# A change to a kernel

A Trainium2 kernel in Tile. Each change is traced through the code before it is run; then its result is given, and at the end why.

## The inputs

From the reference program:

~~~python
D_MODEL = 1024
BATCH = 1
SEQ = 1024
DEPTH = 1
HEAD_DIM = 64
D_MIX = D_MODEL
A_WIDTH = D_MIX // 4
A_HEADS = A_WIDTH // HEAD_DIM
B_WIDTH = D_MIX // 2
B_HEADS = B_WIDTH // HEAD_DIM
B_KV_HEADS = B_HEADS // 4
B_GROUP = B_HEADS // B_KV_HEADS
WINDOW = 128
C_WIDTH = D_MIX // 4
C_HEADS = C_WIDTH // HEAD_DIM
CHUNK = 64
D_FF = (11 * D_MODEL) // 4
CONV_WIDTH = 3
PLE_DIM = 256
ROPE_THETA = 10000.0
EPS = 1e-6
PART_SIZES = [A_WIDTH, A_WIDTH, A_WIDTH, A_WIDTH,
              B_WIDTH, B_KV_HEADS * HEAD_DIM, B_KV_HEADS * HEAD_DIM,
              C_WIDTH, C_WIDTH, C_WIDTH, C_WIDTH]
D_IN = int(sum(PART_SIZES))
SPLITS = [int(v) for v in np.cumsum(PART_SIZES)[:-1]]
kernel_name = "hybrid_hgrn2_swa_retention_trunk"
_drawn_inputs = setup_inputs
def setup_inputs(seed: int = 0) -> dict:
    key = jax.random.key(seed)
    ks = jax.random.split(key, 20)
    nrm = lambda k, shape, scale: jax.random.normal(k, shape, jnp.float32) * scale
    x = nrm(ks[0], (BATCH, SEQ, D_MODEL), 1.0)
    p = nrm(ks[1], (DEPTH, BATCH, SEQ, PLE_DIM), 1.0)
    offset = jax.random.randint(ks[2], (BATCH, 1), 0, 4096, dtype=jnp.int32)
    positions = (offset + jnp.arange(SEQ, dtype=jnp.int32)[None, :]).astype(jnp.int32)
    return {
        "x": x,
        "p": p,
        "positions": positions,
        "attn_norm": 1.0 + nrm(ks[3], (DEPTH, D_MODEL), 0.02),
        "w_in": nrm(ks[4], (DEPTH, D_MODEL, D_IN), D_MODEL ** -0.5),
        "hgrn_lb": nrm(ks[5], (DEPTH, A_WIDTH), 0.5),
        "hgrn_gnorm": 1.0 + nrm(ks[6], (DEPTH, A_WIDTH), 0.02),
        "attn_sinks": nrm(ks[7], (DEPTH, B_HEADS), 1.0),
        "w_out": nrm(ks[8], (DEPTH, D_MIX, D_MODEL), 0.5 * D_MIX ** -0.5),
        "ffn_norm": 1.0 + nrm(ks[9], (DEPTH, D_MODEL), 0.02),
        "w_gate": nrm(ks[10], (DEPTH, D_MODEL, D_FF), D_MODEL ** -0.5),
        "w_up": nrm(ks[11], (DEPTH, D_MODEL, D_FF), D_MODEL ** -0.5),
        "conv_w": nrm(ks[12], (DEPTH, CONV_WIDTH, D_FF), CONV_WIDTH ** -0.5),
        "conv_b": nrm(ks[13], (DEPTH, D_FF), 0.02),
        "w_down": nrm(ks[14], (DEPTH, D_FF, D_MODEL), 0.5 * D_FF ** -0.5),
        "ple_norm": 1.0 + nrm(ks[15], (DEPTH, D_MODEL), 0.02),
        "w_ple_gate": nrm(ks[16], (DEPTH, D_MODEL, D_MODEL), D_MODEL ** -0.5),
        "w_ple_proj": nrm(ks[17], (DEPTH, PLE_DIM, D_MODEL), 0.5 * PLE_DIM ** -0.5),
        "final_norm": 1.0 + nrm(ks[18], (D_MODEL,), 0.02),
    }
def setup_inputs(seed=0):
    import zlib
    import numpy as np
    out = dict(_drawn_inputs(seed))
    spreads = {}
    factors = {'attn_norm': 6.364,
     'hgrn_gnorm': 8.0,
     'attn_sinks': 200.0,
     'ffn_norm': 6.621,
     'conv_b': 21.901,
     'ple_norm': 200.0,
     'final_norm': 24.334,
     'p': 3.026,
     'w_ple_gate': 4.531,
     'w_ple_proj': 3.029}
    for name, (base, spread) in spreads.items():
        noise = np.random.default_rng([zlib.crc32(name.encode()), seed]).standard_normal(out[name].shape)
        drawn = base * np.exp(spread * noise) if base else spread * noise
        out[name] = __import__('jax').numpy.asarray(drawn.astype(out[name].dtype))
    for name, factor in factors.items():
        out[name] = (out[name] * factor).astype(out[name].dtype)
    return out
~~~

## The kernel

This version passes the check below. Parts that the changes do not touch are left out, as marked.

~~~python
import functools
from contextlib import ExitStack
import numpy as np
import concourse.bass as bass
import concourse.tile as tile
from concourse import mybir
from concourse._compat import with_exitstack
F32 = mybir.dt.float32
F32R = mybir.dt.float32r
I32 = mybir.dt.int32
U8 = mybir.dt.uint8
AF = mybir.ActivationFunctionType
ALU = mybir.AluOpType
AX = mybir.AxisListType
PSUM = bass.MemoryType.PSUM
P = 128
T = 1024
D = 1024
KD = D // P
NC = T // P
NF = 22
EPS = 1e-6
# ... lines 23 to 30 stand in the diff
LATE = ("bq1", "bq2", "bq3", "cg0", "cg1")
C_G1, C_G2, C_G3, C_G4 = 0, 8, 16, 24
C_CW, C_CB, C_GN, C_LB = 32, 32 + 66, 32 + 88, 32 + 90
N_SM = 32 + 92
TWO_PI = 2.0 * np.pi
def _parts():
    parts, rest = [], TWO_PI
    for _ in range(3):
        m, e = np.frexp(rest)
        p = np.ldexp(np.round(m * 256.0), int(e) - 8)
        parts.append(float(p))
        rest -= p
    parts.append(float(np.float32(rest)))
    return parts
PI_PARTS = _parts()
MAGIC = float(1.5 * 2**23)
PI_IN = float(np.nextafter(np.float32(np.pi), np.float32(0)))
DBG = []
@with_exitstack
def trunk(ctx: ExitStack, tc: tile.TileContext, a, out, dbg):
    nc = tc.nc
    V, S, G, TE = nc.vector, nc.scalar, nc.gpsimd, nc.tensor
    cp = ctx.enter_context(tc.tile_pool(name="const", bufs=1))
    big = ctx.enter_context(tc.tile_pool(name="big", bufs=16))
    wp = ctx.enter_context(tc.tile_pool(name="wp", bufs=2))
# ... lines 56 to 59 left out
    def pg(name):
        return ps.tile([P, H2], F32, tag="g", bufs=3, name=name)
    def b1(name):
        return ps.tile([P, H2], F32, tag="b1", bufs=5, name=name)
    def half(h):
        return slice(h * H2, (h + 1) * H2)
    def chunk(c):
        return slice(c * P, (c + 1) * P)
    def split_w(raw, shape, name, e=V):
        hi = wp.tile(shape, F32R, tag="whi", bufs=2, name=f"wh_{name}")
        S.copy(hi, raw)
        lo = wp.tile(shape, F32R, tag="wlo", bufs=2, name=f"wl_{name}")
        e.tensor_tensor(out=lo, in0=raw, in1=hi.bitcast(F32), op=ALU.subtract)
        return hi, lo
    def load_w(src, nk, name, n=P, e=V):
        with tc.high_priority(offset=3000):
            raw = wp.tile([P, nk, n], F32, tag="wraw", bufs=1, name=f"wr_{name}")
            nc.sync.dma_start(raw, src)
            return split_w(raw, [P, nk, n], name, e)
    def mm3(o, wh, wl, xh, xl, first, last, on=False):
        TE.matmul(o, wh, xh, start=first, stop=False, skip_group_check=on)
        TE.matmul(o, wh, xl, start=False, stop=False, skip_group_check=on)
        TE.matmul(o, wl, xh, start=False, stop=last, skip_group_check=on)
    ident = cp.tile([P, P], F32, name="ident")
    small = cp.tile([P, N_SM], F32, name="small")
    ones = cp.tile([P, 2], F32, name="ones")
    rs1 = cp.tile([P, T], F32, tag="rs", bufs=1, name="rs1")
    G.memset(ones, 1.0)
    def col(i):
        return small[:, i:i + 1]
    def rsqrt(y, v, n, pool):
        h = pool.tile([P, n], F32, tag="rq_h", bufs=2, name="rq_h")
        t = pool.tile([P, n], F32, tag="rq_t", bufs=2, name="rq_t")
        V.tensor_scalar(out=t.bitcast(I32), in0=v.bitcast(I32), scalar1=1, scalar2=None,
                        op0=ALU.logical_shift_right)
        V.tensor_scalar(out=y.bitcast(I32), in0=t.bitcast(I32), scalar1=-1.0, scalar2=float(0x5F3759DF),
                        op0=ALU.mult, op1=ALU.add)
        V.tensor_scalar(out=h, in0=v, scalar1=-0.5, scalar2=None, op0=ALU.mult)
        for _ in range(3):
            V.tensor_tensor(out=t, in0=y, in1=y, op=ALU.mult)
            V.tensor_tensor(out=t, in0=t, in1=h, op=ALU.mult)
            V.scalar_tensor_tensor(out=y, in0=t, scalar=1.5, in1=y, op0=ALU.add, op1=ALU.mult)
    def rms_sum(acc, cols, name, rest=None):
        n = (cols.stop - cols.start) // P
        pt = b1(f"ss_{name}")
        for c in range(n):
            ac = slice(cols.start + c * P, cols.start + (c + 1) * P)
# ... lines 107 to 109 left out
        v = cp.tile([P, 8], F32, tag="rb_v", bufs=2, name=f"rb_v{name}")
        y = cp.tile([P, 8], F32, tag="rb_y", bufs=2, name=f"rb_y{name}")
        V.tensor_scalar(out=v[:, :n], in0=pt[:, :n], scalar1=1.0 / D, scalar2=EPS, op0=ALU.mult, op1=ALU.add)
        rsqrt(y[:, :n], v[:, :n], n, cp)
        return y[:, :n]
    def rms_spread(y, name):
        pb = b1(f"rb_{name}")
# ... lines 117 to 120 left out
    def rms_bc(acc, rs, cols, name, rest=None):
        y = rms_sum(acc, cols, name, rest)
        n = y.shape[-1]
        for c0 in range(0, n, 4):
            m = min(4, n - c0)
            pb = rms_spread(y[:, c0:c0 + m], name)
            if rs is None:
                return pb
            S.copy(rs[:, cols.start + c0 * P:cols.start + (c0 + m) * P], pb)
# ... lines 130 to 140 left out
    xh, xl = [], []
    acc = ap.tile([P, T], F32, tag="zq", bufs=2, name="acc1")
    first = [[(pg if n * 2 + h < 3 else b1)(f"z_{FT[n]}{h}") for h in range(2)] for n in range(NS)]
    S.copy(ones[:, 1:2], ones[:, 0:1])
    idle = ap.tile([P, H2], F32, tag="st", bufs=2, name="idle")
    V.memset(idle, 0.0)
    pt = b1("idle")
# ... lines 148 to 150 left out
    with tc.high_priority(offset=100000):
        xs = [ap.tile([P, T], F32, tag="zg", bufs=4, name=f"x{k}") for k in range(4)]
        xs += [ap.tile([P, T], F32, tag=t, bufs=1, name=f"x{4 + k}") for k, t in enumerate(("ob", "zo"))]
        both = ap.tile([P, 2, T], F32, tag="ob2", bufs=1, name="x67")
        xs += [both[:, k, :] for k in range(2)]
        for k in range(KD):
            x = xs[k]
            hi = big.tile([P, T], F32R, tag="big", name=f"xh{k}")
            lo = big.tile([P, T], F32R, tag="big", name=f"xl{k}")
            if k % 2 == 0:
                raw = ap.tile([P, 2, NS * P], F32, tag=("s0", "s1", "kt", "zt")[k // 2], bufs=1, name=f"wr_s{k}")
                nc.sync.dma_start(raw, a["w_first"][k // 2])
            for h in range(2):
                nc.sync.dma_start(x[:, half(h)], a["xT"][k][:, half(h)])
            if k % 2 == 0:
                wh, wl = split_w(raw, [P, 2, NS * P], f"s{k}")
            for h in range(2):
                S.mul(hi[:, half(h)], x[:, half(h)], col(C_G1 + k))
                V.scalar_tensor_tensor(out=lo[:, half(h)], in0=x[:, half(h)], scalar=col(C_G1 + k),
                                       in1=hi[:, half(h)].bitcast(F32), op0=ALU.mult, op1=ALU.subtract)
            if k == 0:
                S.square(acc, x)
            else:
                sq = ap.tile([P, T], F32, tag="zv", bufs=2, name=f"sq{k}")
                S.square(sq, x)
                V.tensor_tensor(out=acc, in0=acc, in1=sq, op=ALU.add)
            xh.append(hi)
            xl.append(lo)
            for n in range(NS):
                for h in range(2):
                    w = slice(n * P, n * P + P)
                    mm3(first[n][h], wh[:, k % 2, w], wl[:, k % 2, w], hi[:, half(h)], lo[:, half(h)],
                        k == 0, k == KD - 1)
# ... lines 184 to 188 left out
    G.tensor_copy(lmask, lm32)
    S.dma_start(sink, a["sinks"].to_broadcast([P, 8]))
    V.tensor_scalar(out=nsink, in0=sink, scalar1=-1.0, scalar2=None, op0=ALU.mult)
    def project(name, post):
        wh, wl = load_w(a["w_in"][FT.index(name) - NS], KD, name, e=G if name in LATE else V)
        os = [pg(f"z_{name}{h}") for h in range(2)]
        steps = [(h, k) for h in range(2) for k in range(KD)]
        if name == FT[-1]:
            steps = [(h, k) for k in range(KD) for h in range(2)]
        for n, (h, k) in enumerate(steps):
            mm3(os[h], wh[:, k, :], wl[:, k, :], xh[k][:, half(h)], xl[k][:, half(h)], k == 0, k == KD - 1)
            if n % 4 == 3 and n < 2 * KD - 1:
                yield 2.6
        post(os)
# ... lines 203 to 222 left out
    def zt(name, tag, bufs):
        return ap.tile([P, T], F32, tag=tag, bufs=bufs, name=name)
# ... lines 225 to 228 left out
    def transposed(src, name, evac):
        for h in range(2):
            pt = b1(f"{name}{h}")
            for c in range(4):
                TE.transpose(pt[:, chunk(c)], src[:, chunk(h * 4 + c)], ident)
            evac(h, pt.rearrange("p (c d) -> p c d", c=4))
    def token_major(src, name, tag, bufs):
        t = ap.tile([P, NC, P], F32, tag=tag, bufs=bufs, name=name)
        transposed(src, "t" + name, lambda h, pt: S.copy(t[:, h * 4:h * 4 + 4, :], pt))
# ... lines 238 to 244 left out
    def head_out(po, dst):
        pv = po.rearrange("p (c d) -> p c d", c=NC)
        sq = ap.tile([P, NC, 64], F32, tag="kt", bufs=1, name="hsq")
        S.square(sq, pv)
        v = ap.tile([P, NC], F32, tag="hv", bufs=2, name="hv")
        y = ap.tile([P, NC], F32, tag="hy", bufs=2, name="hy")
        V.tensor_reduce(out=v, in_=sq, axis=AX.X, op=ALU.add)
        V.tensor_scalar(out=v, in0=v, scalar1=1.0 / 64, scalar2=EPS, op0=ALU.mult, op1=ALU.add)
        rsqrt(y, v, NC, ap)
        V.tensor_tensor(out=dst.rearrange("p c (e d) -> p (c e) d", e=2), in0=pv,
                        in1=y[:, :, None].to_broadcast([P, NC, 64]), op=ALU.mult)
    def states(kt, vt, decay, name):
        st = ap.tile([P, NC, 2, 64], F32, tag="st", bufs=2, name=f"st{name}")
        for hd in range(2):
            G.memset(st[hd * 64:hd * 64 + 64, :, 1 - hd, :], 0.0)
        yield st
        for c0 in (0, 4):
            n = min(4, NC - 1 - c0)
            pu = b1(f"u{name}")
            for c in range(n):
                TE.matmul(pu[:, chunk(c)], kt[:, c0 + c, :], vt[:, c0 + c, :], start=True, stop=True)
            for c in range(c0, c0 + n):
                for hd in range(2):
                    r = slice(hd * 64, hd * 64 + 64)
# ... lines 269 to 271 left out
                    else:
                        V.scalar_tensor_tensor(out=st[r, c + 1, hd, :], in0=st[r, c, hd, :], scalar=decay(hd, c),
                                               in1=u, op0=ALU.mult, op1=ALU.add)
            yield 0.9
    def mixed(zo, sT, kt, vt, q, decay, name):
        steps = states(kt, vt, decay, name)
        st = next(steps)
        yield from steps
        for h in range(2):
            po = b1(f"po{name}{h}")
            for c in range(h * 4, h * 4 + 4):
# ... lines 283 to 285 left out
                for hd in range(2):
                    r = slice(hd * 64, hd * 64 + 64)
# ... lines 288 to 290 left out
    def split(src, gain, name, e=V, parts=1):
        hi, lo = [big.tile([P, T], F32R, tag="big", name=x + name) for x in "hl"]
        for i in range(parts):
            c = slice(i * T // parts, (i + 1) * T // parts)
            if gain is None:
                S.copy(hi[:, c], src[:, c])
                e.tensor_tensor(out=lo[:, c], in0=src[:, c], in1=hi[:, c].bitcast(F32), op=ALU.subtract)
            else:
                S.mul(hi[:, c], src[:, c], gain)
                V.scalar_tensor_tensor(out=lo[:, c], in0=src[:, c], scalar=gain, in1=hi[:, c].bitcast(F32),
                                       op0=ALU.mult, op1=ALU.subtract)
        return hi, lo
# ... lines 303 to 314 left out
    V.tensor_tensor(out=lbt, in0=small[:, C_LB:C_LB + 2], in1=small[:, C_LB:C_LB + 2], op=ALU.subtract)
    S.activation(lbt, lbt, AF.Exp)
    V.reciprocal(oml, lbt)
    V.tensor_tensor(out=lbt, in0=lbt, in1=oml, op=ALU.mult)
    V.tensor_tensor(out=lbt, in0=lbt, in1=lbt, op=ALU.subtract)
    V.tensor_scalar(out=oml, in0=lbt, scalar1=-1.0, scalar2=1.0, op0=ALU.mult, op1=ALU.add)
    def hgrn_f(j, of):
# ... lines 322 to 324 left out
        S.activation(k, f, AF.Sigmoid, scale=-1.0)
        S.activation(f, f, AF.Sigmoid)
        V.tensor_scalar(out=k, in0=k, scalar1=oml[:, j:j + 1], scalar2=None, op0=ALU.mult)
        V.tensor_scalar(out=f, in0=f, scalar1=oml[:, j:j + 1], scalar2=lbt[:, j:j + 1], op0=ALU.mult, op1=ALU.add)
        return f, k
    def hgrn_q(j, o):
        q = ap.tile([P, 2, 2, H2], F32, tag=("qs", "ob2")[j], bufs=1, name=f"q{j}")
        for hd in range(2):
            r = slice(hd * 64, hd * 64 + 64)
            G.memset(q[r, :, 1 - hd, :], 0.0)
        for h in range(2):
            for hd in range(2):
                r = slice(hd * 64, hd * 64 + 64)
                V.tensor_tensor(out=q[r, h, hd, :], in0=o[h][r], in1=rs1[r, half(h)], op=ALU.mult)
        return q
    def hgrn(j, zo, f, q, k, v):
# ... lines 341 to 344 left out
        def diagonal(h):
            for hd in range(2):
                r = slice(hd * 64, hd * 64 + 64)
                pt = b1(f"l{j}d{h}{hd}")
# ... lines 349 to 354 left out
        def level(n, h):
            m = LEVELS[n]
            keys = 64 if m == 64 else P
            pt = b1(f"l{j}{n}{h}")
# ... lines 359 to 370 left out
        for h in range(2):
            diagonal(h)
            qv = q[:, h, :, :]
            V.tensor_tensor(out=qv, in0=qv, in1=f[:, None, half(h)].to_broadcast([P, 2, H2]), op=ALU.mult)
            yield 1.75
        fm, off = f, 0
        for n, m in enumerate(LEVELS):
            nb = H2 // (2 * m)
# ... lines 379 to 395 left out
        for hd in range(2):
            r = slice(hd * 64, hd * 64 + 64)
            S.copy(qp[r].rearrange("p (h t) -> p h t", h=2), q[r, :, hd, :])
        yield from mixed(zo, sT, kt, vt, qp, lambda hd, c: fm[hd * 64:hd * 64 + 64, c:c + 1], f"a{j}")
    cosT = ap.tile([P, T], F32, name="cosT")
    sinT = ap.tile([P, T], F32, name="sinT")
    def rope_tables():
# ... lines 403 to 405 left out
        S.dma_start(pi.bitcast(I32), a["pos"].to_broadcast([P, T]))
        V.tensor_copy(ang, pi.bitcast(I32))
        yield
        V.tensor_scalar(out=ang, in0=ang, scalar1=rope[:, 0:1], scalar2=None, op0=ALU.mult)
        V.tensor_scalar(out=n, in0=ang, scalar1=float(1.0 / TWO_PI), scalar2=MAGIC, op0=ALU.mult, op1=ALU.add)
        yield
        V.tensor_scalar(out=n, in0=n, scalar1=MAGIC, scalar2=None, op0=ALU.subtract)
        for c in PI_PARTS:
            V.scalar_tensor_tensor(out=ang, in0=n, scalar=-c, in1=ang, op0=ALU.mult, op1=ALU.add)
            yield
        V.tensor_scalar(out=ang, in0=ang, scalar1=PI_IN, scalar2=-PI_IN, op0=ALU.min, op1=ALU.max)
        S.activation(sinT, ang, AF.Sin, scale=rope[:, 1:2])
        yield
        S.activation(n, ang, AF.Abs)
        V.tensor_scalar(out=n, in0=n, scalar1=-1.0, scalar2=float(np.pi / 2), op0=ALU.mult, op1=ALU.add)
# ... lines 421 to 431 left out
    def roped(o, name, tag, bufs):
# ... lines 433 to 439 left out
        (G if name in LATE else V).tensor_tensor(out=t, in0=t, in1=sinT, op=ALU.mult)
        V.tensor_tensor(out=z, in0=z, in1=t, op=ALU.add)
        return z
    def retention(j, zo, k, q, v):
# ... lines 444 to 449 left out
        for h in range(2):
            for hd in range(2):
                r = slice(hd * 64, hd * 64 + 64)
                pt = b1(f"sc{j}{h}{hd}")
# ... lines 454 to 461 left out
        V.tensor_tensor(out=qv, in0=qv, in1=qdec[:, j:j + 1, :].to_broadcast([P, NC, P]), op=ALU.mult)
# ... lines 463 to 467 left out
    def window(k, vt, heads):
        ks2, kl2 = k
        vd = ap.tile([P, NC, P], F32, tag="kt", bufs=1, name="vd")
        V.tensor_tensor(out=vd[:, :NC - 1, :], in0=vt[:, :NC - 1, :], in1=vt[:, 1:, :], op=ALU.subtract)
        todo = [(i, hd, n0) for i in range(4) for hd in range(2) for n0 in range(0, NC, 2)]
        live = {}
        def first(i, hd, n0):
# ... lines 475 to 481 left out
            pt = b1(f"sb{i}{hd}{n0}")
# ... lines 483 to 485 left out
            for n in (n0, n0 + 1):
                ks = slice((n - 1) * P, (n + 1) * P) if n else slice(0, P)
# ... lines 488 to 490 left out
            u0 = 0 if n0 else 1
            if not n0:
                V.tensor_tensor(out=sm[:, 0, :], in0=sm[:, 0, :], in1=wmask, op=ALU.add)
            V.copy_predicated(sm[:, u0:, :], lmask[:, 0:1, :].to_broadcast([P, 2 - u0, P]), pv[:, u0:, 0, :])
# ... lines 495 to 503 left out
        def second(i, hd, n0, pr):
            tp = b1(f"tb{i}{hd}{n0}")
# ... lines 506 to 512 left out
        def third(i, hd, n0, pT):
            r = slice(hd * 64, hd * 64 + 64)
            if n0 == 0:
                live["po"] = b1(f"pob{i}{hd}")
# ... lines 517 to 523 left out
            if n0 == NC - 2:
# ... lines 525 to 528 left out
                V.tensor_tensor(out=den, in0=den, in1=es, op=ALU.add)
# ... lines 530 to 533 left out
        for x in range(len(todo) + 2):
            if x < len(todo):
                prs[x] = first(*todo[x])
# ... lines 537 to 542 left out
    def window_out(i, zo):
        hi = big.tile([P, T], F32R, tag="big", name=f"hmb{i}")
        lo = big.tile([P, T], F32R, tag="big", name=f"lmb{i}")
        def evac(h, pt):
            pt = pt.rearrange("p c d -> p (c d)")
            S.copy(hi[:, half(h)], pt)
            V.tensor_tensor(out=lo[:, half(h)], in0=pt, in1=hi[:, half(h)].bitcast(F32), op=ALU.subtract)
        transposed(zo.rearrange("p c d -> p (c d)"), f"mb{i}", evac)
        dump(f"mixb{i}", hi)
        return hi, lo
    with tc.high_priority(offset=100000):
        rms_bc(acc, rs1, slice(0, T), "x")
    got = {}
    def keep(name, fn):
        def post(o):
            got[name] = fn(o)
# ... lines 559 to 573 left out
    def mix_tile(name, z, gate, gain):
        mix[name] = gated(z, got[gate], gain, name)
        yield 0.9
    v = plain(first[2], "ai0", "zt", 1)
    f, k = hgrn_f(0, first[0])
    q = hgrn_q(0, first[1])
# ... lines 580 to 583 left out
    f, k = got["af1"]
    za = z
    z = out_tile("oa1")
    mixed_in(hgrn(1, z, f, got["aq1"], k, got["ai1"]),
# ... lines 588 to 590 left out
    mixed_in(retention(0, zc[0], got["ck0"], got["cq0"], got["cv0"]),
             tiles_of(rot("ck1", "zk"), mix_tile("a1", z, "ag1", gain(1)), rot("cq1", "zq"), value("cv1")), 1, 5.0)
    mixed_in(retention(1, zc[1], got["ck1"], got["cq1"], got["cv1"]),
             tiles_of(rot("bk", "zk"), value("bv"), rot("bq0", "zq")), 1)
    vb = token_major(got["bv"], "vb", "zv", 2)
    kl2 = [ap.tile([P, T], F32R, tag="st", bufs=2, name=f"kl{hd}") for hd in range(2)]
    ks2 = [ap.tile([P, T], F32R, tag=f"s{hd}", bufs=1, name=f"kh{hd}") for hd in range(2)]
    for hd in range(2):
        r = slice(hd * 64, hd * 64 + 64)
        for x in (0, 64):
            S.copy(ks2[hd][x:x + 64], got["bk"][r])
        for x in (0, 64):
            V.tensor_tensor(out=kl2[hd][x:x + 64], in0=got["bk"][r], in1=ks2[hd][r].bitcast(F32), op=ALU.subtract)
    zb = [None] * 4
    def heads(i):
        q = []
        qs = ap.tile([P, 2, T], F32R, tag="qs", bufs=1, name=f"qs{i}")
        for hd in range(2):
            r = slice(hd * 64, hd * 64 + 64)
            o = slice(64 - hd * 64, P - hd * 64)
            t = qs[:, hd, :]
            S.copy(t[r], got[f"bq{i}"][r])
            V.tensor_tensor(out=t[o], in0=got[f"bq{i}"][r], in1=t[r].bitcast(F32), op=ALU.subtract)
            q.append(t)
        if i == 1:
            both = ap.tile([P, 2, NC, P], F32, tag="ob2", bufs=1, name="ob12")
            zb[1:3] = [both[:, x, :, :] for x in range(2)]
        elif i != 2:
            zb[i] = ap.tile([P, NC, P], F32, tag="zt" if i else "ob", bufs=1, name=f"ob{i}")
        return q, zb[i]
    mixed_in(window((ks2, kl2), vb, heads),
             tiles_of(rot("bq1", "zq"), rot("bq2", "zq"), rot("bq3", "zq"), gates("cg0"), gates("cg1")), 0.82, 8.0)
    mh = [split(mix[n], None, n, G) for n in ("a0", "a1")]
    mh += [window_out(i, zb[i]) for i in range(4)]
    mh += [split(gated(zc[j], got[f"cg{j}"], None, f"c{j}"), None, f"c{j}") for j in range(2)]
# ... lines 626 to 632 stand in the diff
        if tag in ("wraw", "whi", "wlo"):
            return wp.tile(list(shape), dt, tag=tag, bufs=1 if tag == "wraw" else 2, name=name)
        return fp.tile(list(shape), dt, tag=tag, bufs=BUFS[tag], name=name)
    def two(tile_):
        return tile_.rearrange("p (a t) -> p a t", a=2)
    def hl(hi, lo, src, e=V):
        S.copy(hi, src)
        e.tensor_tensor(out=lo, in0=src, in1=hi.bitcast(F32), op=ALU.subtract)
    def sum_squares(acc, src, first, cols=slice(0, T), tag="us", e=G):
        if first:
            S.square(acc[:, cols], src[:, cols])
        else:
            sq = f4(tag, "sq2")
            S.square(sq[:, cols], src[:, cols])
# ... lines 647 to 653 stand in the diff
    pT = []
    wpp = []
    def load_raw(src, name, n):
        with tc.high_priority(offset=3000):
            raw = f4("wraw" if n < 3 else ("w4", "w5", "wraw")[n % 3], f"wr_{name}", (P, KD, P))
            nc.sync.dma_start(raw, src)
            return split_w(raw, [P, KD, P], name)
    def out_tile_half(d, h):
        wh, wl = load_raw(a["w_out"][d], f"wo{d}{h}", 8 * h + d)
        c = half(h)
        nc.sync.dma_start(r[d][:, c], a["xT"][d][:, c])
        o = pg(f"o{d}{h}")
        for k in range(KD):
            mm3(o, wh[:, k, :], wl[:, k, :], mh[k][0][:, c], mh[k][1][:, c], k == 0, k == KD - 1)
        V.tensor_tensor(out=r[d][:, c], in0=o, in1=r[d][:, c], op=ALU.add)
        G.dma_start(r_dram[d][:, c], r[d][:, c])
        sum_squares(acc2, r[d], d == 0, c, tag="ws", e=G if d < KD - 2 else V)
    def norm(d, h, rs):
        c = half(h)
        V.scalar_tensor_tensor(out=r[d][:, c], in0=r[d][:, c], scalar=col(C_G2 + d), in1=rs, op0=ALU.mult, op1=ALU.mult)
    def first_halves(rs):
        for j in range(4):
            t = f4("hx", f"b1{j}", (P, 2, 2, H2), F32R)
            for i in range(2):
                norm(j + 4 * i, 0, rs)
                hl(t[:, 0, i, :], t[:, 1, i, :], r[j + 4 * i][:, half(0)])
                B[1 + i][j] = (t[:, 0, i, :], t[:, 1, i, :])
    def load_p():
        for h in range(2):
            raw = f4(("gs", "cv")[h], f"p{h}", (P, 2, H2))
            nc.sync.dma_start(raw, a["pT"][:, :, half(h)])
            t = f4("hx", f"pT{h}", (P, 2, 2, H2), F32R)
            hl(t[:, 0], t[:, 1], raw)
            pT.append(t)
    for d in range(KD):
        out_tile_half(d, 0)
    for d in range(KD):
# ... lines 691 to 699 left out
    for n, (h, i, d) in enumerate((h, i, d) for h in range(2) for i in range(2) for d in range(4)):
        hi, lo = wpp[i]
        o = pg(f"pp{n}")
        for k in range(2):
            mm3(o, hi[:, d, k, :], lo[:, d, k, :], pT[h][:, 0, k, :], pT[h][:, 1, k, :], k == 0, k == 1)
        if d % 2 == 0:
            st = f4(("gs", "cv", "us")[n // 2 % 3], f"pst{n}", (P, 2, H2))
        S.copy(st[:, d % 2, :], o)
        if d % 2:
            G.dma_start(pp_dram[h][i * 4 + d - 1:i * 4 + d + 1].rearrange("d p t -> p d t"), st)
        if n == 1:
            with tc.high_priority(offset=100):
                y = rms_sum(acc2, half(1), "r1")
        if n == 3:
            with tc.high_priority(offset=5):
                rs2 = rms_spread(y, "r1")
    def form(n, j, src, tag):
        t = f4(tag, f"b{n}{j}", (P, 2, H2), F32R)
        hl(t[:, 0], t[:, 1], src)
        B[n][j] = (t[:, 0], t[:, 1])
    def minus(out, x, y):
        V.tensor_tensor(out=out, in0=x, in1=y, op=ALU.subtract)
    def weights_up_1(f):
        g = f4("ws" if f == 2 else "w5" if f > 2 and f % 2 else "wraw", f"wg{f}")
        nc.sync.dma_start(g.rearrange("p (k c) -> p k c", k=KD), a["w_gu"][f, 0])
        hi, lo = [f4(t, f"{t}g{f}", dt=F32R) for t in ("whi", "wlo")]
        hl(hi, lo, g)
        return g, {n + 1: (hi[:, half(n)], lo[:, half(n)]) for n in range(2)}
    def weights_up_2(f, g, A):
        u = f4("ws", f"wu{f}")
        nc.sync.dma_start(u.rearrange("p (k c) -> p k c", k=KD), a["w_gu"][f, 1])
        def put(src, ns, hi, lo):
# ... lines 732 to 749 stand in the diff
            self.bank = {}
        def prod(self, n):
            to = {2: "a", 5: "d", 3: "d"}.get(n, "b")
            first = to not in self.bank
            if first:
                self.bank[to] = (pg if to == "a" else b1)(f"g{to}{self.f}")
            wh, wl = [x.rearrange("p (k c) -> p k c", k=4) for x in self.A[n]]
            for k in range(4):
                xh, xl = B[n][k]
                mm3(self.bank[to], wh[:, k, :], wl[:, k, :], xh, xl, first and k == 0, k == 3, not first)
        def early(self):
            self.prod(1)
            self.prod(2)
        def rest(self):
            f, bank = self.f, self.bank
            gs, cv, us = [f4(t, f"{t}{f}") for t in ("gs", "cv", "us")]
            g0, g1 = [gs[:, half(i)] for i in range(2)]
            u0, u1 = [us[:, half(i)] for i in range(2)]
            def w(j):
                return col(C_CW + 3 * f + j)
            def copy(out, to):
                S.copy(out, bank[to])
            def plus(out, to):
                V.tensor_tensor(out=out, in0=bank[to], in1=out, op=ALU.add)
            def conv():
                S.activation(cv, gs, AF.Identity, bias=col(C_CB + f), scale=w(2))
                V.scalar_tensor_tensor(out=cv[:, 1:], in0=gs[:, :T - 1], scalar=w(1), in1=cv[:, 1:],
                                       op0=ALU.mult, op1=ALU.add)
                V.scalar_tensor_tensor(out=cv[:, 2:], in0=gs[:, :T - 2], scalar=w(0), in1=cv[:, 2:],
                                       op0=ALU.mult, op1=ALU.add)
                S.activation(cv, cv, AF.Gelu_apprx_tanh)
# ... lines 781 to 783 left out
            if f == 0:
                self.prod(5)
                copy(u1, "d")
# ... lines 787 to 792 left out
                plus(u1, "b")
            else:
                if f > 2:
                    s1 = fp.tile([P, H2], F32, tag="s1", bufs=1, name=f"s1{f}")
                    self.prod(1)
                    copy(s1, "b")
                    self.prod(5)
                    copy(u1, "d")
                self.prod(6)
                copy(g1, "b")
                if f > 2:
                    self.prod(2)
                    V.tensor_tensor(out=g0, in0=bank["a"], in1=s1, op=ALU.add)
                else:
                    self.prod(5)
                    copy(u1, "d")
                self.prod(7)
                plus(u1, "b")
                self.prod(3)
                plus(g1, "d")
                conv()
# ... lines 814 to 820 stand in the diff
        raw, A0 = weights_up_1(0)
        weights_up_2(0, raw, A0)
    for j in range(4):
        norm(j, 1, rs2)
        minus(lft[j], rgt[j], lft[j])
        form(5, j, lft[j], "big")
    with tc.high_priority(offset=3000):
        raw, A1 = weights_up_1(1)
        raw2, A2 = weights_up_1(2)
    for j in range(4):
        norm(j + 4, 1, rs2)
        form(3, j, rgt[j + 4], "big")
    for j in range(4):
        minus(lft[j], rgt[j + 4], lft[j])
        form(6, j, lft[j], "big")
    for j in range(4):
        minus(rgt[j], rgt[j + 4], rgt[j])
        form(7, j, rgt[j], "big")
    for j in range(4):
        minus(lft[j + 4], lft[j + 4], lft[j])
        form(4, j, lft[j + 4], "r")
    units = [Unit(0, A0), Unit(1, A1), Unit(2, A2)]
    for x in units:
        x.early()
    weights_up_2(1, raw, A1)
    units[0].rest()
    units[1].rest()
    with tc.high_priority(offset=150):
        weights_up_2(2, raw2, A2)
    units[2].rest()
    for f in range(3, NF):
# ... lines 852 to 948 stand in the diff
        c = slice(t0, t1)
        w = t1 - t0
        ogs, pts = [], []
        def gate_in(d):
            t = f4("big", f"pt{d}{n}")[:, :w]
            V.tensor_tensor(out=t, in0=ogs[d], in1=rs3[:, c], op=ALU.mult)
            S.activation(t, t, AF.Sigmoid)
            V.tensor_tensor(out=t, in0=pts[d // 2][:, d % 2, :], in1=t, op=ALU.mult)
            V.tensor_tensor(out=r[d][:, c], in0=r[d][:, c], in1=t, op=ALU.add)
            if d < KD - 1:
                sum_squares(acc4[0], r[d], d == 0, c, "ws", V)
            else:
                V.tensor_tensor(out=t, in0=r[d][:, c], in1=r[d][:, c], op=ALU.mult)
                last_sq.append(t)
            S.mul(r[d][:, c], r[d][:, c], col(C_G4 + d))
        for d in range(KD):
            if d % 2 == 0:
                with tc.high_priority(offset=200):
                    t = f4("hx", f"ppt{d}{n}", (P, 2, w))
                    h = t0 // H2
                    G.dma_start(t, pp_dram[h][d:d + 2, :, t0 - h * H2:t1 - h * H2].rearrange("d p t -> p d t"))
                    pts.append(t)
            g0, g1 = wpg[d]
            og = pg(f"pg{d}{n}")[:, :w]
            for k in range(KD):
# ... lines 974 to 981 stand in the diff
                gate_in(d - 1)
        gate_in(KD - 1)
    def finish(n, t0, t1):
        c = slice(t0, t1)
        w = t1 - t0
        pb = rms_bc(acc4[0][:, c], None, slice(0, w), f"f{n}", last_sq[n])
        for d in range(0, KD, 2):
            V.tensor_tensor(out=r2[d // 2][:, :, c], in0=r2[d // 2][:, :, c],
                            in1=pb[:, None, :].to_broadcast([P, 2, w]), op=ALU.mult)
            nc.sync.dma_start(out[d:d + 2, :, c].rearrange("d p t -> p d t"), r2[d // 2][:, :, c])
    last_sq = []
    before = None
    for n, (t0, t1) in enumerate(PIECES):
        embed(n, t0, t1, before)
        before = functools.partial(finish, n, t0, t1)
    before()
INV_FREQ = [float.fromhex(s) for s in (
    "0x1.0p+0 0x1.7ff222p-1 0x1.1feb34p-1 0x1.afd136p-2 0x1.43d136p-2 0x1.e5a846p-3 0x1.6c310ep-3 0x1.111aeep-3 "
# ... lines 1000 to 1003 left out
def constants():
# ... lines 1005 to 1007 left out
    for n, m in enumerate(LEVELS):
# ... lines 1009 to 1027 left out
def columns():
    base = dict(aq=0, af=256, ai=512, ag=768, bq=1024, bk=1536, bv=1664, cq=1792, ck=2048, cv=2304, cg=2560)
# ... lines 1030 to 1043 left out
def tiles(w):
    k, n = w.shape
    return w.reshape(k // P, P, n // P, P).transpose(2, 1, 0, 3)
def pairs(w):
    k, n = w.shape
    return w.reshape(k // (2 * P), 2, P, n).transpose(0, 2, 1, 3)
def cols(v):
    return v.reshape(-1, P).T
def layout(x, p, positions, attn_norm, w_in, hgrn_lb, hgrn_gnorm, attn_sinks, w_out, ffn_norm, w_gate, w_up, conv_w,
           conv_b, w_down, ple_norm, w_ple_gate, w_ple_proj, final_norm):
    cw = conv_w[0].reshape(3, NF, P).transpose(2, 1, 0).reshape(P, 3 * NF)
    a = {
        "xT": x[0].T.reshape(KD, P, T),
        "pT": p[0, 0].T.reshape(2, P, T).transpose(1, 0, 2),
        "pos": positions.reshape(1, T),
        "w_in": tiles(w_in[0][:, columns()])[NS:],
        "w_first": pairs(w_in[0][:, columns()[:NS * P]]),
        "w_out": tiles(w_out[0][mix_rows()]),
        "w_gu": np.stack([tiles(w_gate[0]), tiles(w_up[0])], 1),
        "w_pg": tiles(w_ple_gate[0]),
        "w_pp": tiles(w_ple_proj[0]).reshape(2, 4, P, 2, P).transpose(0, 2, 1, 3, 4).reshape(2, P, 8, P),
        "sinks": attn_sinks.reshape(1, 8),
# ... lines 1066 to 1075 stand in the diff
    import concourse.bacc as _bacc
    from concourse.bass_utils import run_bass_kernel_spmd as _run
    nc = _bacc.Bacc("TRN2", target_bir_lowering=False, num_devices=1)
    arrays = layout(**{n: np.asarray(v) for n, v in inputs.items()})
    aps = {n: nc.dram_tensor(n, v.shape, mybir.dt.from_np(v.dtype), kind="ExternalInput").ap()
           for n, v in arrays.items()}
    out = nc.dram_tensor("out", (KD, P, T), F32, kind="ExternalOutput").ap()
    dbg = {n: nc.dram_tensor("dbg_" + n, s, F32, kind="ExternalOutput").ap() for n, s in DBG}
    with tile.TileContext(nc) as tc:
        trunk(tc, aps, out, dbg)
    r = _run(nc, [arrays], core_ids=[0])
    y = r.results[0]["out"]
    return np.ascontiguousarray(y.reshape(D, T).T).reshape(1, T, D)
~~~

## The check

Each version is built for the chip and then run in the instruction-level simulator with its race detector on. The run must end, and the outputs must be finite and agree with the reference within bounds. A version can fail by a data race, a semaphore race, a deadlock, NaN or inf, wrong values, a read of memory that it has not written, or a refusal by the build. The simulator fills memory that was never written with NaN and refuses most reads of bytes that still belong to an earlier tile. Tile gives a tile its slot at its first write; tiles of one tag take their slots in the order in which the code first writes them, while other ready work may be reordered; a deadlock over slots is found when the kernel is built. The race detector takes semaphore waits and drains, with what follows from them, as order. Queue order serves between TensorE's matmuls and transposes, except in the row-tile case below; on another engine it does not order a compute instruction's write after an earlier compute instruction's read, whatever the distance. It also counts as data races, when nothing orders them, two engines on one PSUM bank and 32-partition quadrant, reads included; two matmuls from different row tiles of one tiling mode into one bank and quadrant; and two Pool instructions in which different Q7 cores both read or both write the same 16 partitions, the cores being counted from each operand's start partition. A wait on an engine's compute instruction covers its earlier compute instructions. Most reads of SBUF or PSUM bytes last written under another tensor's name are refused, padding included.

## Change 1, to the kernel above

~~~diff
--- before.py
+++ after.py
@@ -23,8 +23,8 @@
 H2 = 512
 LEVELS = (1, 2, 4, 8, 16, 32, 64)
 PIECES = ((0, 512), (512, 768), (768, 1024))
-NR, NE = 12, 3
-NK = NF - NR - NE
+NJ = NF // 2
+DOWN = (1, 2, 6, 5, 7, 3, 4)
 FT = ["af0", "aq0", "ai0", "af1", "aq1", "ai1", "ag0", "ck0", "cq0", "cv0", "ag1", "ck1", "cq1", "cv1",
       "bk", "bv", "bq0", "bq1", "bq2", "bq3", "cg0", "cg1"]
 NS = 3
@@ -626,7 +626,7 @@
     att.__exit__(None, None, None)
     fp = ctx.enter_context(tc.tile_pool(name="ffn", bufs=1))
     dp = ctx.enter_context(tc.tile_pool(name="spill", bufs=1, space=bass.MemoryType.DRAM))
-    BUFS = {"hx": 6, "r": 8, "gs": 1, "cv": 1, "us": 1, "w4": 1, "w5": 1, "ws": 4}
+    BUFS = {"hx": 6, "r": 8, "gs": 1, "cv": 1, "us": 2, "w4": 1, "w5": 1, "ws": 3}
     def f4(tag, name, shape=(P, T), dt=F32):
         if tag == "big":
             return big.tile(list(shape), dt, tag="big", name=name)
@@ -647,7 +647,11 @@
             e.tensor_tensor(out=acc[:, cols], in0=acc[:, cols], in1=sq[:, cols], op=ALU.add)
     r_dram = [dp.tile([P, T], F32, name=f"rd{d}") for d in range(KD)]
     pp_dram = [dp.tile([KD, P, H2], F32, name=f"ppd{h}") for h in range(2)]
-    h3_dram = [dp.tile([P, T], F32, name=f"h3d{f}") for f in range(NF)]
+    he_dram = [dp.tile([P, H2], F32, name=f"hed{j}") for j in range(NJ)]
+    ho_dram = [dp.tile([P, T], F32, name=f"hod{j}") for j in range(NJ)]
+    ta_dram = [dp.tile([P, T], F32, name=f"tad{j}") for j in range(NJ)]
+    tb_dram = [dp.tile([P, T], F32, name=f"tbd{j}") for j in range(NJ)]
+    s_dram = [dp.tile([4, P, H2], F32, name=f"sd{j}") for j in range(NJ)]
     B = {n: [None] * 4 for n in range(1, 8)}
     acc2 = f4("ws", "acc2")
     r = [f4("r", f"r{d}") for d in range(KD)]
@@ -732,18 +736,16 @@
             hl(hi, lo, src)
             for i, n in enumerate(ns):
                 A[n] = (hi[:, half(i)], lo[:, half(i)])
-        s = f4("ws", f"s13{f}")
+        s = f4("ws", f"s12{f}")
         V.tensor_tensor(out=s[:, half(0)], in0=u[:, half(0)], in1=u[:, half(1)], op=ALU.add)
-        minus(s[:, half(1)], g[:, half(0)], u[:, half(0)])
-        z = f4("ws", f"s24{f}")
-        minus(z[:, half(0)], s[:, half(0)], g[:, half(0)])
-        minus(z[:, half(1)], g[:, half(1)], z[:, half(0)])
-        t = f4("hx", f"f13{f}", (P, 2, T), F32R)
-        put(s, (5, 7), t[:, 0], t[:, 1])
-        put(z, (6, 3), *[f4(t, f"{c}f24{f}", dt=F32R) for c, t in zip("hl", ("r", "r") if f else ("ws", "w5"))])
+        minus(u[:, half(0)], g[:, half(0)], u[:, half(0)])
+        minus(s[:, half(1)], s[:, half(0)], g[:, half(0)])
+        t = f4("hx", f"f12{f}", (P, 2, T), F32R)
+        put(s, (5, 6), t[:, 0], t[:, 1])
+        minus(g[:, half(1)], g[:, half(1)], s[:, half(1)])
+        put(u, (7, 4), *[f4(t, f"{c}f34{f}", dt=F32R) for c, t in zip("hl", ("r", "r") if f else ("us", "w5"))])
         t = f4("w4", f"f4{f}", dt=F32R)
-        hl(t[:, half(0)], t[:, half(1)], u[:, half(1)])
-        A[4] = (t[:, half(0)], t[:, half(1)])
+        put(g[:, half(1)], (3,), t[:, half(0)], t[:, half(1)])
     class Unit:
         def __init__(self, f, A):
             self.f, self.A = f, A
@@ -814,7 +816,31 @@
             self.prod(4)
             V.tensor_tensor(out=u0, in0=bank["b"], in1=cv[:, half(0)], op=ALU.mult)
             V.tensor_tensor(out=u1, in0=u1, in1=cv[:, half(1)], op=ALU.mult)
-            G.dma_start(h3_dram[f], us)
+            j = f // 2
+            if f % 2 == 0:
+                G.dma_start(he_dram[j], u1)
+                even.append(us)
+                return
+            G.dma_start(ho_dram[j], us)
+            e0, e1 = [even[j][:, half(i)] for i in range(2)]
+            t1, t2 = [cv[:, half(i)] for i in range(2)]
+            minus(t1, e0, e1)
+            minus(t2, u0, t1)
+            G.dma_start(ta_dram[j], cv)
+            minus(e0, u0, e0)
+            minus(e1, u1, t2)
+            G.dma_start(tb_dram[j], even[j])
+    def sums_down(n):
+        j, c = n // 2, slice(n % 2 * 256, n % 2 * 256 + 256)
+        t = cp.tile([P, 4, 256], F32, tag="rs", bufs=1, name=f"sd{n}")
+        G.dma_start(t, a["w_dn"][j][:, :, c].rearrange("b p c -> p b c"))
+        a11, a12, a21, a22 = [t[:, i, :] for i in range(4)]
+        V.tensor_tensor(out=a22, in0=a21, in1=a22, op=ALU.add)
+        minus(a21, a11, a21)
+        minus(a11, a22, a11)
+        minus(a12, a12, a11)
+        G.dma_start(s_dram[j][:, :, c].rearrange("b p c -> p b c"), t)
+    even = []
     lft = [t[:, half(0)] for t in r]
     rgt = [t[:, half(1)] for t in r]
     with tc.high_priority(offset=3000):
@@ -852,97 +878,100 @@
         with tc.high_priority(offset=3000):
             raw, A = weights_up_1(f)
             weights_up_2(f, raw, A)
+        sums_down(f - 3)
         Unit(f, A).rest()
-    def h3_parts(f, again, hi, lo):
-        with tc.high_priority(offset=600 if again else 250):
-            raw = f4("ws", f"h3r{f}{again}")
-            (G if again else nc.sync).dma_start(raw, h3_dram[f])
-            hl(hi, lo, raw)
-        return hi, lo
-    def weights_down(src, n, name):
-        with tc.high_priority(offset=400):
-            raw, hi, lo = [f4(t, f"wd{name}{t}", (P, n, P), dt)
-                           for t, dt in (("wraw", F32), ("whi", F32R), ("wlo", F32R))]
-            nc.sync.dma_start(raw, src)
-            hl(hi, lo, raw)
-        return hi, lo
-    def down(o, w, i, x, h, first, last):
-        mm3(o, w[0][:, i, :], w[1][:, i, :], x[0][:, half(h)], x[1][:, half(h)], first, last)
-    def streamed(f, again):
-        return h3_parts(f, again, *[f4("r", f"{c}3{f}{again}", dt=F32R) for c in "hl"])
-    def kept(f):
-        if f == NF - 1 or f == NF - 2:
-            t = f4("hx", f"h3{f}", (P, 2, T), F32R)
-            return h3_parts(f, 0, t[:, 0], t[:, 1])
-        return h3_parts(f, 0, *[f4("big", f"{c}3{f}", dt=F32R) for c in "hl"])
-    def banks(p):
-        return [[(pg if d * 2 + h < 3 else b1)(f"d{p}{d}{h}") for h in range(2)] for d in range(4)]
+    for n in range(NF - 3, NF):
+        sums_down(n)
+    steps = [(i, j) for i in DOWN for j in range(NJ)]
+    raws = {}
+    def operands(i, j):
+        w = a["w_dn"][j]
+        x = {1: w[0], 2: w[1], 4: w[3], 6: s_dram[j][0], 3: s_dram[j][1], 7: s_dram[j][2], 5: s_dram[j][3]}[i]
+        y = {1: he_dram[j], 2: ho_dram[j][:, half(1)], 3: ho_dram[j][:, half(0)], 5: ta_dram[j][:, half(0)],
+             6: ta_dram[j][:, half(1)], 7: tb_dram[j][:, half(0)], 4: tb_dram[j][:, half(1)]}[i]
+        return x, y
+    def parts(g):
+        with tc.high_priority(offset=300):
+            if g % 2 == 0:
+                raws[g // 2] = f4("hx", f"hr{g}", (P, 4, H2))
+                for x in range(4 * (g // 2), min(len(steps), 4 * (g // 2) + 4)):
+                    nc.sync.dma_start(raws[g // 2][:, x % 4, :], operands(*steps[x])[1])
+            n = min(2, len(steps) - 2 * g)
+            rw = f4("ws" if g % 2 else "wraw", f"wdr{g}", (P, 2, H2))
+            for x in range(n):
+                nc.sync.dma_start(rw[:, x, :], operands(*steps[2 * g + x])[0])
+            got = []
+            for raw, tags in ((rw, ("whi", "wlo")), (raws[g // 2][:, g % 2 * 2:g % 2 * 2 + 2, :], ("big", "big"))):
+                hi, lo = [f4(t, f"{c}{t}d{g}", (P, 2, H2), F32R) for c, t in zip("hl", tags)]
+                hl(hi[:, :n], lo[:, :n], raw[:, :n])
+                got.append((hi, lo))
+        return got
     r = [None] * KD
     r2 = []
+    gs3 = {}
     acc3 = []
-    gs3 = {}
+    TAGS3 = [("r", "r")] * 4 + [("gs", "cv"), ("us", "us"), ("w4", "w5"), ("big", "big")]
     def residual(i):
         t = f4("hx", f"rr{i}", (P, 2, T))
         for d in (2 * i, 2 * i + 1):
             r[d] = t[:, d % 2, :]
             nc.sync.dma_start(r[d], r_dram[d])
         r2.append(t)
-    def add_in(d, os):
-        for h in range(2):
-            V.tensor_tensor(out=r[d][:, half(h)], in0=os[h], in1=r[d][:, half(h)], op=ALU.add)
-        if d == 0:
+    def done(d, h):
+        c = half(h)
+        if not acc3:
             acc3.append(f4("ws", "acc3"))
-        sum_squares(acc3[0], r[d], d == 0, tag="ws", e=G if d < KD - 2 else V)
-    def split3(d, tags):
-        hi, lo = [f4(t, f"{c}p{d}", dt=F32R) for t, c in zip(tags, "hl")]
-        for c in [half(0), half(1)] if d == KD - 1 else [slice(0, T)]:
-            S.mul(hi[:, c], r[d][:, c], col(C_G3 + d))
-            V.scalar_tensor_tensor(out=lo[:, c], in0=r[d][:, c], scalar=col(C_G3 + d), in1=hi[:, c].bitcast(F32),
-                                   op0=ALU.mult, op1=ALU.subtract)
-        gs3[d] = (hi, lo)
+        if d == (0 if h else 4):
+            S.square(acc3[0][:, c], r[d][:, c])
+        else:
+            sq = fp.tile([P, H2], F32, tag="s1", bufs=1, name=f"sq{d}{h}")
+            S.square(sq, r[d][:, c])
+            V.tensor_tensor(out=acc3[0][:, c], in0=acc3[0][:, c], in1=sq, op=ALU.add)
+        if d not in gs3:
+            gs3[d] = [f4(t, f"{c}p{d}", dt=F32R) for t, c in zip(TAGS3[d], "hl")]
+        hi, lo = gs3[d]
+        S.mul(hi[:, c], r[d][:, c], col(C_G3 + d))
+        V.scalar_tensor_tensor(out=lo[:, c], in0=r[d][:, c], scalar=col(C_G3 + d), in1=hi[:, c].bitcast(F32),
+                               op0=ALU.mult, op1=ALU.subtract)
     wpg = {}
     def gate_weights(d):
-        with tc.high_priority(offset=500):
-            raw = f4("ws" if d < 3 or d % 2 else "wraw", f"wpg{d}")
+        with tc.high_priority(offset=300 if d > 2 else 0):
+            raw = f4("us" if d < 3 else "ws" if d % 2 else "wraw", f"wpg{d}")
             nc.sync.dma_start(raw.rearrange("p (k c) -> p k c", k=KD), a["w_pg"][d])
             tags = ("whi", "wlo") if d in (3, 4) else ("big", "big")
             hi, lo = [f4(t, f"{c}pg{d}", dt=F32R) for t, c in zip(tags, "hl")]
             hl(hi, lo, raw)
             wpg[d] = [x.rearrange("p (k c) -> p k c", k=KD) for x in (hi, lo)]
-    os = banks(0)
-    h3 = {}
-    for f in range(NF):
-        x = streamed(f, 0) if f < NR else kept(f)
-        h3[f] = x
-        w = weights_down(a["w_dn0"][f], 4, f"a{f}")
-        if f == NF - 4:
-            for i in range(2):
-                residual(i)
+    TO = {1: (0, 1), 6: (0, 0), 7: (4, 0), 4: (4, 1), 2: (0, 1), 5: (4, 0), 3: (0, 0)}
+    DONE = {2: (0, 1), 7: (4, 0), 3: (0, 0), 4: (4, 1)}
+    got = {}
+    bank = {}
+    for n, (i, j) in enumerate(steps):
+        if n % 2 == 0:
+            got[n // 2] = parts(n // 2)
+        if n == 4:
+            for x in range(4):
+                residual(x)
+        (wh, wl), (xh, xl) = got[n // 2]
+        to = "y" if i in (2, 5, 3) else "x"
+        new = i in (1, 2, 5)
+        if new and j == 0:
+            bank[to] = [(pg if (d < 2 if to == "y" else d == 0) else b1)(f"d{i}{d}") for d in range(4)]
         for d in range(4):
-            for h in range(2):
-                down(os[d][h], w, d, x, h, f == 0, f == NF - 1)
-    for d in range(4):
-        add_in(d, os[d])
-    os = banks(1)
-    for n, f in enumerate([*range(NR, NR + NE), *range(NR)]):
-        x = streamed(f, 1) if f < NR else h3[f]
-        w = weights_down(a["w_dn1"][f], 4, f"b{f}")
-        for d in range(4):
-            for h in range(2):
-                down(os[d][h], w, d, x, h, n == 0, False)
-    for d in range(4):
-        split3(d, ("r", "r"))
-    for i in range(2, 4):
-        residual(i)
-    for d in range(4):
-        w = weights_down(a["w_dn2"][d], NK, f"c{d}")
-        for x in (d,) if d < 3 else range(3, KD):
-            gate_weights(x)
-        for h in range(2):
-            for i in range(NK):
-                down(os[d][h], w, i, h3[NR + NE + i], h, False, i == NK - 1)
-        add_in(4 + d, os[d])
-        split3(4 + d, (("gs", "cv"), ("us", "w4"), ("w5", "ws"), ("big", "big"))[d])
+            mm3(bank[to][d], wh[:, n % 2, d * P:d * P + P], wl[:, n % 2, d * P:d * P + P], xh[:, n % 2, :],
+                xl[:, n % 2, :], new and j == 0, j == NJ - 1, not new)
+        if j == NJ - 1:
+            d0, h = TO[i]
+            for d in range(4):
+                V.tensor_tensor(out=r[d0 + d][:, half(h)], in0=bank[to][d], in1=r[d0 + d][:, half(h)], op=ALU.add)
+            if i in DONE:
+                d0, h = DONE[i]
+                for d in range(4):
+                    done(d0 + d, h)
+            if i in (6, 5, 7):
+                gate_weights((6, 5, 7).index(i))
+    for d in range(3, KD):
+        gate_weights(d)
     rs3 = cp.tile([P, T], F32, tag="rs", bufs=1, name="rs3")
     acc4 = []
     def embed(n, t0, t1, before):
@@ -974,8 +1003,10 @@
                 mm3(og, g0[:, k, :], g1[:, k, :], gs3[k][0][:, c], gs3[k][1][:, c], k == 0, k == KD - 1)
             ogs.append(og)
             if n == 0 and d == 0:
-                rms_bc(acc3[0], rs3, slice(0, T), "p")
+                rms_bc(acc3[0], rs3, half(0), "p0")
                 acc4.append(f4("ws", "acc4"))
+            if n == 0 and d == 4:
+                rms_bc(acc3[0], rs3, half(1), "p1")
             if n and d == 1:
                 before()
             if d:
@@ -1066,10 +1097,7 @@
         "small": np.concatenate([cols(attn_norm[0]), cols(ffn_norm[0]), cols(ple_norm[0]), cols(final_norm), cw,
                                  cols(conv_b[0]), cols(hgrn_gnorm[0]), cols(hgrn_lb[0])], 1),
     }
-    wd = w_down[0].reshape(NF, P, KD, P)
-    for i in range(2):
-        a[f"w_dn{i}"] = wd[:NF - NK if i else NF, :, 4 * i:4 * i + 4, :]
-    a["w_dn2"] = wd[NF - NK:, :, 4:, :].transpose(2, 1, 0, 3)
+    a["w_dn"] = w_down[0].reshape(NJ, 2, P, 2, H2).transpose(0, 3, 1, 2, 4).reshape(NJ, 4, P, H2)
     a.update(constants())
     return {n: np.ascontiguousarray(v) for n, v in a.items()}
 def kernel(**inputs):
~~~

### Trace

1. Hunks in order.
 - Constants: `NJ = 11`; `DOWN` fixes the order of seven products.
 - `BUFS`: `us` goes 1 to 2, `ws` 4 to 3.
 - DRAM tiles: `h3_dram` leaves; `he/ho/ta/tb/s_dram` come.
 - `weights_up_2`: sums are formed in place in `u` and `g`; tags `hx`, `us`/`w5` or `r`/`r`, `w4`.
 - `Unit.rest`: even units keep `us` in `even`; odd units write four DRAM tiles. `sums_down` is new, in tag `rs`.
 - Down projection: 77 steps, `parts`, `done`, `TAGS3`, gate weights inside the loop, two groups of four PSUM banks.
 - `embed`: `rs3` is made per half.
 - Layout: `w_dn` of shape (11, 4, 128, 512).

2. Does `weights_up_2` still form the same A's? Before, A5 = u0+u1, A7 = g0-u0, A6 = A5-g0, A3 = g1-A6, A4 = u1. Now `s` holds A5 and A6, `u` holds g0-u0 and u1 for `(7, 4)`, and `g[:, half(1)]` becomes g1-A6 for `(3,)`. With one n, `put` takes `hi[:, half(0)]` of a 512-wide slice, which is whole. The values agree. `g` was already split by `hl` in `weights_up_1`, and its later overwrite is tracked by Tile.

3. Slots of `ws` at three: `wu{f}` and `s12{f}` per unit, beside `acc2` at f=0 and beside `wg2` at f=1 and 2. Each comes to three at most. For `us` during the units: `hf34` of unit 0 takes one, `us0` the other; `us1` follows when unit 0 has finished products 7 and 4; `us2` follows when `us1` or `even[0]` is released in unit 1. No cycle. Lines 691 to 699 and 787 to 792 are left out and carry nothing here.

4. Down sums. With `w_dn` index = 2*(output half) + parity, a11..a22 are w[0..3]. `a22` = a21+a22 = S1; `a21` = a11-a21 = S3; `a11` = S1-a11 = S2; `a12` = a12-S2 = S4. Stored as [S2, S4, S3, S1], which `operands` reads as 6, 3, 7, 5. n runs 0..18 in the unit loop (`f - 3`) and 19..21 after, so each `s_dram[j]` gets both 256-column halves.

5. Data side: is the swapped token half consistent? Take B11 = e1, B12 = e0, B21 = u1, B22 = u0. t1 = e0-e1 is T1, t2 = u0-t1 is T2, e0 becomes u0-e0 = T3, e1 becomes u1-t2, the negative of T4. `ta` feeds 5 and 6, `tb` feeds 7 and 4. So the product 4 is added where the usual scheme subtracts it.

6. Accumulation by hand. i=1 opens x: P1 to (0,1). i=2 opens y: P2 to (0,1), complete. i=6 on x: P1+P6 to (0,0). i=5 opens a new y: P5 to (4,0). i=7 on x: P1+P6+P7 to (4,0), complete. i=3 on y: P5+P3 to (0,0), complete. i=4 on x to (4,1), complete. All four quadrants agree with the scheme. Continuing with `start=False` adds where the bits are set, as the Trainium skill's PSUM page has it. Banks: x uses one `g` and three `b1`, y two `g` and two `b1`, a total of 3 and 5, the pool's counts.

7. Indices of `parts`. g=0 loads steps 0..3, and g=1 uses slots 2 and 3 of the same `hx` tile. g=38 has n=1 and reads only `xh[:, 0, :]`, which `hl(hi[:, :n], ...)` wrote. `hx`: four residuals plus two rolling raws make six. `big`: 6 for gate weights 0..2, 2 for `gs3[7]`, the rest rolling.

8. `acc3`: half 1 begins at d=0 (i=2) and half 0 at d=4 (i=7), as `if d == (0 if h else 4)` says. `rs3` half 0 is written before `gate_in(0)` and half 1 before piece 1. Good.

9. Now the tag `us` in this phase, two slots. Users in code order:
 - i=6 end: `gate_weights(0)`, raw in `us` because of `"us" if d < 3`.
 - i=5 end: `gate_weights(1)`, raw in `us`.
 - i=7 end: `if i in DONE` runs first, with DONE[7] = (4, 0), so `done(4..7, 0)` runs. `TAGS3[5]` is `("us", "us")` (index 4 is `("gs", "cv")`), so `done(5, 0)` makes both `hp5` and `lp5` in `us` and writes them with `S.mul` and `scalar_tensor_tensor`.
 - Then `if i in (6, 5, 7): gate_weights((6, 5, 7).index(i))` calls `gate_weights(2)`, whose raw is again `us`.

10. Can `wpg2` raw obtain a slot? The two raws of gates 0 and 1 are released after their `hl`, and `hp5`, `lp5` take both slots. They are read by `embed` through `gs3[k][0][:, c]` with k=5, for every d of every piece, and are written again by `done(5, 1)` at i=4. Their release therefore comes after the last piece's matmuls.

11. Does anything break the chain? `embed` at d=2 takes `g0, g1 = wpg[2]`, which `hl(hi, lo, raw)` writes from that raw. So the raw's DMA needs the release of `hp5` or `lp5`, the release needs the d=2 matmuls, and these need the raw. The offset is `300 if d > 2 else 0`, so d=2 has no earlier place; tiles of one tag are first written in code order anyway, and `wpg2` stands after `hp5` and `lp5`. `BUFS["us"]` is 2, with no third slot. The cycle is closed.

12. The remaining places. `gate_weights(3..7)` use `ws` and `wraw`: three `ws` slots hold `acc3` and rolling raws, which drain. `acc4` and `sq2` fit beside `acc3`. `sums_down` reuses `rs` between `rs1` and `rs3`, 4 KiB in each. The `us`/`ws` sizes trade 4 KiB for 4 KiB.

13. Weighing: the arithmetic, indices, PSUM banks and other tags close. The one fault is the `us` tag: the operand pair of `gs3[5]` holds both slots for the rest of the kernel before `wpg2` asks for one. It holds on every schedule that keeps tag order, and would be found at the build as a slot deadlock, before any simulation.

Verdict before the run: it deadlocks (chance of passing: 5 in 100).

### Result

The version deadlocked.

~~~text
DeadlockException: Deadlock detected!
Tile hr32_8830 (needed by I-8831, InstDMACopy from kernel.py::898) is waiting for a slot of tag 'hx' of pool 'ffn' (bufs=6); all of that tag's slots are held by hr28_8680, hr30_8755, rr0_7610, rr1_7613, rr2_7616, rr3_7619.
Tile wdr32_8835 (needed by I-8836, InstDMACopy from kernel.py::902) is waiting for a slot of tag 'wraw' of pool 'wp' (bufs=1); all of that tag's slots are held by wdr30_8760.
Tile wpg2_8662 (needed by I-8663, InstDMACopy from kernel.py::940) is waiting for a slot of tag 'us' of pool 'ffn' (bufs=2); all of that tag's slots are held by hp5_8644, lp5_8645.
Tile hwhid30_8763 (needed by I-8765, InstTensorCopy from kernel.py::639) is waiting for a slot of tag 'whi' of pool 'wp' (bufs=2); all of that tag's slots are held by hwhid28_8688, hwhid29_8723.
Tile wdr35_8969 (needed by I-8970, InstDMACopy from kernel.py::902) is waiting for a slot of tag 'ws' of pool 'ffn' (bufs=3); all of that tag's slots are held by acc3_7958, wdr31_8795, wdr33_8894.
If the tiles on a line above must be live at the same time, raise bufs= for their tag or give some of them another tag.
  line 1112, in kernel: with tile.TileContext(nc) as tc:
~~~

## Trying a fix

Steps 9 to 11 found it: wpg2_8662 waits for `us` (bufs=2), held by hp5_8644 and lp5_8645, whose last readers in `embed` follow gate 2. The raw must be first written before `done(5, 0)`, so the call moves above the `DONE` block; no tag or count changes.

~~~diff
--- before.py
+++ after.py
@@ -965,10 +965,10 @@
             for d in range(4):
                 V.tensor_tensor(out=r[d0 + d][:, half(h)], in0=bank[to][d], in1=r[d0 + d][:, half(h)], op=ALU.add)
+            if i in (6, 5, 7):
+                gate_weights((6, 5, 7).index(i))
             if i in DONE:
                 d0, h = DONE[i]
                 for d in range(4):
                     done(d0 + d, h)
-            if i in (6, 5, 7):
-                gate_weights((6, 5, 7).index(i))
     for d in range(3, KD):
         gate_weights(d)
~~~

The `us` order becomes wpg0, wpg1, wpg2, hp5, lp5, and each raw is released after its `hl`. The `big` tag then places gate 2 before hp7 and lp7: eight kept, eight rolling; later fourteen kept and two for `pt`. The other waits in the message should follow from wpg2. Space is unchanged. The remaining risk is a race or wrong value that the build fault hid, which the recount of sums and quadrants does not show. Chance of passing: 85 in 100.

The patched version passed the check.

The patched version passed the check; it was not run on a chip. The run agrees with the new order and the `big` count, and no further fault appeared. In the cause, "The raw must be first written before `done(5, 0)`" holds only while that raw keeps tag `us`; another tag was not tried. The patch cures the fault. `lp5` is now first written only after gate 2's `hl` has read its raw, since `hp5` keeps the other slot. No other printed place needs the same move.

## Why change 1 failed

A tile that stays live until work that depends on a later tile of its tag must leave that later tile a slot. The rule follows from first writes in code order and from `BUFS`, which gives `us` two slots.

Before the change no gate raw used `us`: `gate_weights` took its raws from `ws` or `wraw`, so the one kept `us` tile had nothing of its tag waiting behind it.

The other waits of the message likely follow through `big`: the operands of group 28 stand in code behind gate 2's split, so the matmuls of step 56 stall. The pass agrees with this, since all waits went with the one move.

On a chip. The build stops while the instructions are being ordered, so no program exists and nothing reaches a chip.

The trace in hindsight. The forecast of a deadlock was right, and steps 9 to 11 decided it. One detail of step 1 is false: odd units write three DRAM tiles, `ho_dram`, `ta_dram` and `tb_dram`, not four; the even units write `he_dram`. Nothing in the forecast rests on that count. Step 11 closes the ring through the d=2 matmuls of `embed`, which the code supports, but the build stopped earlier: `hr32` and `wdr32` belong to step 64, in product 3. The trace did not follow the `big` tiles of gate 2 that likely cause this. Step 12's `ws` raws drain only once the `us` ring is gone. The patched version bears out that drain and the outcome of steps 2 to 8. Step 3 says that left-out lines carry nothing for its counts, which the printed code cannot show; the pass agrees with it.

To carry over. When a tag is shared between short-lived staging tiles and tiles kept for later work, list its first writes in code order, branch by branch at one loop trip, and check that no staging tile comes after the kept tiles fill every slot if their last readers need it.
